# A change to a kernel

A Trainium2 kernel in raw Bass for eight cores. Each change is traced through the code before it is run; then its result is given, and at the end why.

## The inputs

From the reference program:

~~~python
D_MODEL = 1024
BATCH = 2
SEQ = 8192
DEPTH = 1
CHUNK = 64
N_LEFT_CHUNKS = 8
BAND = (N_LEFT_CHUNKS + 1) * CHUNK
MIX_WIDTH = D_MODEL
CONV_WIDTH = MIX_WIDTH // 2
ATTN_WIDTH = MIX_WIDTH - CONV_WIDTH
HEAD_DIM = 64
N_HEADS = ATTN_WIDTH // HEAD_DIM
CONV_KERNEL = 31
MAX_REL = 128
D_FF = 2816
FFN_CONV_KERNEL = 3
IN_COLS = 2 * CONV_WIDTH + 3 * ATTN_WIDTH
EPS = 1e-6
NEG_INF = -1e30
kernel_name = "chunk_causal_conformer_hybrid_block"
def setup_inputs(seed: int = 0) -> dict:
    key = jax.random.key(seed)
    ks = jax.random.split(key, 20)
    L = DEPTH
    nrm = jax.random.normal
    f32 = jnp.float32
    return {
        "x": nrm(ks[0], (BATCH, SEQ, D_MODEL), f32),
        "norm_mix_pre": 1.0 + 0.05 * nrm(ks[1], (L, D_MODEL), f32),
        "w_in": nrm(ks[2], (L, D_MODEL, IN_COLS), f32) * D_MODEL ** -0.5,
        "conv_dw_w": nrm(ks[3], (L, CONV_KERNEL, CONV_WIDTH), f32) * CONV_KERNEL ** -0.5,
        "conv_dw_b": 0.01 * nrm(ks[4], (L, CONV_WIDTH), f32),
        "conv_ln_g": 1.0 + 0.05 * nrm(ks[5], (L, CONV_WIDTH), f32),
        "conv_ln_b": 0.01 * nrm(ks[6], (L, CONV_WIDTH), f32),
        "rel_bias": 0.5 * nrm(ks[7], (L, N_HEADS, 2 * MAX_REL + 1), f32),
        "w_out": nrm(ks[8], (L, MIX_WIDTH, D_MODEL), f32) * MIX_WIDTH ** -0.5,
        "norm_mix_post": 1.0 + 0.05 * nrm(ks[9], (L, D_MODEL), f32),
        "norm_ffn_pre": 1.0 + 0.05 * nrm(ks[10], (L, D_MODEL), f32),
        "w_up": nrm(ks[11], (L, D_MODEL, 2 * D_FF), f32) * D_MODEL ** -0.5,
        "ffn_dw_w": nrm(ks[12], (L, FFN_CONV_KERNEL, 2 * D_FF), f32) * FFN_CONV_KERNEL ** -0.5,
        "ffn_dw_b": 0.01 * nrm(ks[13], (L, 2 * D_FF), f32),
        "w_down": nrm(ks[14], (L, D_FF, D_MODEL), f32) * D_FF ** -0.5,
        "norm_ffn_post": 1.0 + 0.05 * nrm(ks[15], (L, D_MODEL), f32),
    }
~~~

## The kernel

This version passes the check below. Parts that the changes do not touch are left out, as marked.

~~~python
import numpy as np
from contextlib import ExitStack
import concourse.bass as bass
import concourse.mybir as mybir
from concourse.bass_utils import run_bass_kernel_spmd
F32 = mybir.dt.float32
BF16 = mybir.dt.bfloat16
AF = mybir.ActivationFunctionType
ALU = mybir.AluOpType
D = 1024
NT = 21
NQ = 17
QC = NQ * 128
OWN = 2048
DFF = 2816
EPS = 1e-6
NB = 53200
GR = 128
FINE, FINE_END = 9216, 12288
NH = 260
NO = 257
class Sched:
    def __init__(self, nc, es):
        self.nc = nc
        self.es = es
        self.eng = {"pe": nc.tensor, "act": nc.scalar, "dve": nc.vector,
                    "pool": nc.gpsimd, "sp": nc.sync}
        self.sem = {e: es.enter_context(nc.semaphore("s_" + e)) for e in self.eng}
        self.cnt = {e: 0 for e in self.eng}
        self.known = {e: {} for e in self.eng}
        self.wr = {}
        self.rd = {}
# ... lines 33 to 35 left out
        self.cache = {}
        self.ninst = {e: 0 for e in self.eng}
    def cells(self, ap):
        if isinstance(ap, (str, tuple)):
# ... lines 40 to 48 left out
        off = (int(ap.offset) * esz) % row
        free = sorted([(s * esz, n) for s, n in dims[1:] if n > 1 and s != 0], reverse=True)
        runs = []
        def walk(o, d):
            span = sum(s * (n - 1) for s, n in d) + esz
            full = esz
            for s, n in d:
                full *= n
            if not d or full * 2 >= span or span <= 2 * GR:
                runs.append((o, o + span))
                return
            s, n = d[0]
            for i in range(n):
                walk(o + i * s, d[1:])
# ... lines 63 to 65 left out
        for a, b in runs:
            if name != "ps" and FINE <= a < b <= FINE_END:
                out.update(range(-b // 4, -a // 4))
                continue
            for c in range(a // g, (b - 1) // g + 1):
                out.add(("ps", c) if name == "ps" else c)
        out = list(out)
        self.cache[key] = out
        return out
    def _need(self, e, tok, out):
        if tok is None:
            return
        sem, name, val, peng = tok
        if peng == "pe" and e == "pe":
            return
        if self.known[e].get(name, 0) >= val:
            return
        cur = out.get(name)
        if cur is None or cur[2] < val:
            out[name] = tok
    def _emit_waits(self, e, need):
        kn = self.known[e]
        for name, tok in need.items():
            if kn.get(name, 0) >= tok[2]:
                continue
            self.eng[e].wait_ge(tok[0], tok[2])
            kn[name] = tok[2]
            for n, v in self.snap.get((name, tok[2]), {}).items():
                if kn.get(n, 0) < v:
                    kn[n] = v
    def _deps(self, e, rc, wc, extra=None):
# ... lines 97 to 99 left out
        for c in rc:
            self._need(e, self.wr.get(c), need)
            if isinstance(c, tuple) and c[0] == "ps":
                for t in self.rd.get(c, {}).values():
                    if t[3] != e:
# ... lines 105 to 110 left out
    def _record(self, tok, rc, wc):
        for c in rc:
            r = self.rd.get(c)
            if r is None:
                r = self.rd[c] = {}
            cur = r.get(tok[1])
            if cur is None or cur[2] < tok[2]:
                r[tok[1]] = tok
        for c in wc:
            self.wr[c] = tok
            self.rd[c] = {}
    def _cl(self, aps):
        out = []
        for a in aps:
            out += self.cells(a)
        return out
    def op(self, e, fn, reads=(), writes=()):
        rc, wc = self._cl(reads), self._cl(writes)
        self._deps(e, rc, wc)
        ins = fn(self.eng[e])
        self.cnt[e] += 1
        ins.then_inc(self.sem[e], 1)
        tok = (self.sem[e], "s_" + e, self.cnt[e], e)
        self.snap[(tok[1], tok[2])] = dict(self.known[e])
        self._record(tok, rc, wc)
        self.ninst[e] += 1
    def mm(self, fn, reads=(), writes=(), last=True):
        e = "pe"
        rc, wc = self._cl(reads), self._cl(writes)
        self._deps(e, rc, wc)
        ins = fn(self.eng[e])
        self.ninst[e] += 1
        tok = (self.sem[e], "s_pe", self.cnt[e] + 1, e)
        if last:
            self.cnt[e] += 1
            ins.then_inc(self.sem[e], 1)
            self.snap[(tok[1], tok[2])] = dict(self.known[e])
        self._record(tok, rc, wc)
    def dma(self, q, slot, fn, reads=(), writes=()):
        if slot not in self.dsem:
            self.dsem[slot] = [self.es.enter_context(self.nc.semaphore("d_" + slot)), 0]
        rc, wc = self._cl(reads), self._cl(writes)
        self._deps(q, rc, wc, self.dlast.get(slot))
        ins = fn(self.eng[q])
        ds = self.dsem[slot]
        ins.then_inc(ds[0], 16)
        ds[1] += 16
        tok = (ds[0], "d_" + slot, ds[1], None)
        self.dlast[slot] = tok
        self.snap[(tok[1], tok[2])] = dict(self.known[q])
        self._record(tok, rc, wc)
def cat(*lists):
    out = []
    for l in lists:
        out += list(l)
    return out
def build_program():
    nc = bass.Bass("TRN2", target_bir_lowering=False)
    dr = lambda name, shape, dt=F32, kind="ExternalInput": nc.dram_tensor(name, shape, dt, kind=kind).ap()
    xw = dr("xw", [NT * 128, D])
    flag_d = dr("flag", [128, 1])
    w_in_d = dr("w_in", [D, 2560])
    w_out_d = dr("w_out", [D, D])
    w_up_d = dr("w_up", [D, 2 * DFF])
    w_down_d = dr("w_down", [DFF, D])
    gvec_d = dr("gvec", [4, D])
    wsh_d = dr("wsh", [128, 1280])
    mexp_d = dr("mexp", [128, 128])
    smat_d = dr("smat", [128, 128])
    cvt_d = dr("cvt", [128, 40])
    fdw_d = dr("fdw", [128, 44 * 4])
    biasT_d = dr("biasT", [8, 128, 640])
    ident_d = dr("ident", [128, 128])
    out_d = dr("out", [OWN, D], F32, "ExternalOutput")
    h1s = nc.dram_tensor("h1s", [OWN, D], F32).ap()
    scr1 = nc.dram_tensor("scr1", [4, 128, 8, NH], BF16).ap()
    scr2 = nc.dram_tensor("scr2", [4, 8, 128, NO], F32).ap()
    with ExitStack() as es:
        S = Sched(nc, es)
        big = es.enter_context(nc.sbuf_tensor("big", [128, NB], F32))
        PS = es.enter_context(nc.psum_tensor("ps", [128, 8, 512], F32))
        def view(off, shape, dt):
            n = int(np.prod(shape))
            nb = n * (4 if dt == F32 else 2)
            assert off % 4 == 0 and nb % 4 == 0 and off + nb <= NB * 4, (off, nb)
            ap = big[:, off // 4:(off + nb) // 4]
            if dt != F32:
                ap = ap.bitcast(dt)
            if len(shape) == 2:
                ap = ap.rearrange("p (a b) -> p a b", a=shape[0])
            elif len(shape) == 3:
                ap = ap.rearrange("p (a b c) -> p a b c", a=shape[0], b=shape[1])
            return ap
        ident_f = view(0, [128], F32)
        ident_b = view(512, [128], BF16)
        smat = view(768, [128], BF16)
        gbA = view(1024, [1024], F32)
        gbB = view(5120, [1024], F32)
        cvt = view(9216, [40], F32)
        fdw = view(9600, [44, 4], F32)
        flag = view(10304, [1], F32)
        nh1 = view(10308, [1], F32)
        rden = view(10312, [8], F32)
        stat = view(10344, [448], F32)
        stat_i = [0]
        def newstat():
            i = stat_i[0]
            stat_i[0] += 1
            assert stat_i[0] <= 448
            return stat[:, i:i + 1]
        E = view(12288, [8, 1024], BF16)
        kT = view(28672, [4, 13 * 128], BF16)
        V1 = view(41984, [13, 8, 65], BF16)
        qT = [view(55552 + i * 4096, [4, 512], BF16) for i in range(2)]
        qh = view(63744, [4, 32], BF16)
        pT_ring = [view(64000 + i * 2048, [2, 512], BF16) for i in range(3)]
        attn_tok = view(70144, [4, 512], BF16)
        T = [view(64000 + i * 5120, [20, 16, 8], BF16) for i in range(4)]
        hin = view(84480, [4, 8, NH], BF16)
        conv_outT = view(74240, [4, OWN], BF16)
        attn_outT = view(90752, [4, OWN], BF16)
        attn_h = view(107136, [4, 32], BF16)
        conv_h = view(12264, [4, 2], BF16)
        hglu = view(108160, [4, 8, NH], BF16)
        cf = [view(108160 + i * 8320, [8, NO], F32) for i in range(4)]
        zst = [view(108160 + i * 8320, [8 * NO], F32) for i in range(4)]
        mvr = [view(142080 + i * 1152, [NO], F32) for i in range(2)]
        cb_ring = [view(144384 + i * 1152, [2, NO], BF16) for i in range(3)]
        csq_ring = [view(147840 + i * 1152, [2, NO], BF16) for i in range(3)]
        cs2 = [view(142080 + i * 4224, [8 * NO], BF16) for i in range(2)]
        etmp = [view(o, [640], F32) for o in (101120, 103680, 60032)]
        uT = {2: view(124800, [8, 512], BF16), 1: view(132992, [8, 128], BF16), 0: view(135040, [8, 512], BF16)}
        for i in range(3):
            uT[3 + i] = view(176256 + i * 8192, [8, 512], BF16)
        W_qkv = view(151680, [8, 1536], BF16)
        wsh = view(200832, [160, 8], BF16)
        mexp = view(203392, [16, 8], BF16)
        W_glu = view(12288, [8, 1024], BF16)
        xring = [view((28672, 64000)[i // 4] + i % 4 * 4096, [1024], F32) for i in range(8)]
        ubr = [view(45056 + i * 2048, [1024], BF16) for i in range(4)]
        sigr = [view(53248 + i * 2048, [512], F32) for i in range(2)]
        junk1 = view(57344, [1024], BF16)
        wst = [view(84480 + i * 4096, [1024], F32) for i in range(5)]
        W_out = view(151680, [8, 1024], BF16)
        xt4 = [view(168064 + i * 4096, [1024], F32) for i in range(3)]
        h1r4 = [view(180352 + i * 4096, [1024], F32) for i in range(4)]
        ub4 = [view((196736, 198784, 202880)[i], [1024], BF16) for i in range(3)]
        junk4 = view(200832, [1024], BF16)
        u2T = view(12288, [8, 2052], BF16)
        W_down = view(45184, [22, 1024], BF16)
        act = view(90240, [22, 1024], BF16)
        NRING, PF = 8, 6
        wring = [view(135296 + i * 2048, [8, 128], BF16) for i in range(NRING)]
        tA = [view(151680 + i * 4224, [1026], F32) for i in range(3)]
        tB = view(164352, [1024], F32)
        h1f = [view(168448 + i * 4096, [1024], F32) for i in range(2)]
        ot = [view(176640 + i * 4096, [1024], F32) for i in range(2)]
        junkF = view(184832, [1024], BF16)
        xsb = [view(186880 + i * 4224, [1026], F32) for i in range(2)]
        w_in_v = w_in_d.rearrange("(k p) c -> p k c", p=128)
        slot_of = lambda w: 12 if w == 0 else (w - 1) % 12
        psb = lambda b: PS[:, b, :]
        psb16 = lambda b: PS[:, b, :].bitcast(BF16)
        ring_i = [0]
        def nbank(n=6):
            i = ring_i[0] % n
            ring_i[0] += 1
            return i
        def rstd_from(ssq, out, n_feat, m=128):
            tmp = newstat()
            S.op("pool", lambda e: e.tensor_scalar(out=tmp[0:m, :], in0=ssq[0:m, :], scalar1=1.0 / n_feat, scalar2=EPS, op0=ALU.mult, op1=ALU.add),
                 [ssq], [tmp])
            S.op("pool", lambda e: e.tensor_tensor(out=out[0:m, :], in0=tmp[0:m, :], in1=nh1[0:m, :], op=ALU.pow), [tmp, nh1], [out])
        order = [5, 6, 7, 8, 4] + list(range(9, 21)) + [0, 1, 2, 3]
        pos = {w: i for i, w in enumerate(order)}
        grp_of = lambda w: 0 if w < 4 else (1 if w == 4 else 2 + (w - 5) // 4)
        g0_of = {0: 0, 1: 4, 2: 5, 3: 9, 4: 13, 5: 17}
        def x_dma(w, after=()):
            i = pos[w] % 8
            S.dma("sp", "xt%d" % i, lambda e: e.dma_start(out=xring[i], in_=xw[w * 128:(w + 1) * 128, :]), after, [xring[i]])
        def s1a(w):
            xt, ub = xring[pos[w] % 8], ubr[pos[w] % 4]
            ssq, r = newstat(), newstat()
            S.op("act", lambda e: e.activation(out=junk1, in_=xt, func=AF.Square, accum_out=ssq), [xt], [junk1, ssq])
            rstd_from(ssq, r, D)
            S.op("dve", lambda e: e.scalar_tensor_tensor(out=ub, in0=xt, scalar=r, in1=gbA, op0=ALU.mult, op1=ALU.mult),
                 [xt, r, gbA], [ub])
        def s1b(w):
            ub = ubr[pos[w] % 4]
            pt = psb16(6 + pos[w] % 2)
            for k in range(8):
                S.mm(lambda e, k=k: e.transpose(out=pt[:, k * 128:(k + 1) * 128], in_=ub[:, k * 128:(k + 1) * 128], identity=ident_b),
                     [ub[:, k * 128:(k + 1) * 128], ident_b], [pt], last=(k == 7))
        def s1c(w):
            pt = psb16(6 + pos[w] % 2)
            g = grp_of(w)
            j = w - g0_of[g]
            dst = uT[g][:, :, j * 128:(j + 1) * 128]
            S.op("act", lambda e: e.copy(out=dst, in_=pt.rearrange("p (k t) -> p k t", k=8)), [pt], [dst])
        S.op("pool", lambda e: e.memset(nh1, -0.5), [], [nh1])
        def wg_dma(k):
            S.dma("sp", "wg%d" % (k % 5), lambda e: e.dma_start(out=wst[k % 5], in_=w_in_v[:, k, 0:1024]), [], [wst[k % 5]])
        def wg_cast(k):
            S.op("dve", lambda e: e.tensor_copy(out=W_glu[:, k, :], in_=wst[k % 5]), [wst[k % 5]], [W_glu[:, k, :]])
        x_dma(order[0])
        S.dma("sp", "c_g0", lambda e: e.dma_start(out=gbA, in_=gvec_d[0:1, :].partition_broadcast(128)), [], [gbA])
        for w in order[1:4]:
            x_dma(w)
        S.dma("act", "c_id", lambda e: e.dma_start(out=ident_f, in_=ident_d), [], [ident_f])
        warm = newstat()
        S.op("act", lambda e: e.activation(out=warm, in_=nh1, func=AF.Square), [nh1], [warm])
        for k in range(5):
            wg_dma(k)
        S.op("dve", lambda e: e.tensor_copy(out=ident_b, in_=ident_f), [ident_f], [ident_b])
        for w in order[:4]:
            s1a(w)
        for w in order[:4]:
            s1b(w)
            s1c(w)
        for k in range(8):
            if k == 7:
                s1a(order[4])
            wg_cast(k)
            if k < 3:
                wg_dma(5 + k)
            if 1 <= k < 5:
                x_dma(order[3 + k])
        s1a(order[5])
        S.dma("act", "c_flag", lambda e: e.dma_start(out=flag, in_=flag_d), [], [flag])
        S.dma("act", "c_cvt", lambda e: e.dma_start(out=cvt, in_=cvt_d), [], [cvt])
        S.dma("act", "c_fdw", lambda e: e.dma_start(out=fdw, in_=fdw_d.rearrange("p (a b) -> p a b", a=44)), [], [fdw])
        for w in order[8:12]:
            x_dma(w)
        nxt = [12, 6, 6, 0]
        def adv_dma():
            if nxt[0] < len(order):
                x_dma(order[nxt[0]])
                nxt[0] += 1
        def adv_a():
            if nxt[1] < len(order):
                s1a(order[nxt[1]])
                nxt[1] += 1
        def hookfn(lim):
            def f():
                if nxt[2] < lim:
                    w = order[nxt[2]]
                    nxt[2] += 1
                    s1b(w)
                    s1c(w)
                    adv_a()
                    adv_dma()
                    if nxt[3] < 8:
                        k = nxt[3]
                        nxt[3] += 1
                        S.dma("pool", "wq%d" % k, lambda e: e.dma_start(out=W_qkv[:, k, :], in_=w_in_v[:, k, 1024:2560]), [], [W_qkv[:, k, :]])
            return f
        def glu(g, hook, first=False):
            lo = 96 if g == 1 else 0
            N = 32 if g == 1 else 512
            n0 = 0 if g == 1 else 4 + 64 * (g - 2)
            nn = N // 8
            rhs = lambda k: uT[g][:, k, lo:lo + N]
            def fin(c, bg, bv):
                sg = sigr[c % 2][:, :N]
                S.op("act", lambda e: e.activation(out=sg, in_=psb(bg)[:, :N], func=AF.Sigmoid), [psb(bg)], [sg])
                dst = hglu[:, c, :, n0:n0 + nn]
                S.op("dve", lambda e: e.tensor_tensor(out=dst, in0=psb(bv)[:, :N].rearrange("p (n s) -> p s n", s=8),
                                                      in1=sg.rearrange("p (n s) -> p s n", s=8), op=ALU.mult), [psb(bv), sg], [dst])
            def blk(col, b, ks):
                for k in ks:
                    S.mm(lambda e, k=k: e.matmul(psb(b)[:, :N], lhsT=W_glu[:, k, col:col + 128], rhs=rhs(k), start=(k == 0), stop=(k == 7)),
                         [W_glu[:, k, col:col + 128], rhs(k)], [psb(b)], last=(k == 7))
            cols = [((4 + c) * 128, c * 128) for c in range(4)]
            if first:
                banks = [nbank() for _ in range(6)]
                for k in range(8):
                    for j in range(6):
                        blk(cols[j // 2][j % 2], banks[j], [k])
                for w in order[4:6]:
                    s1b(w)
                for c in range(3):
                    fin(c, banks[2 * c], banks[2 * c + 1])
                for w in order[4:6]:
                    s1c(w)
                    adv_a()
                    adv_dma()
                cs_ = [3]
            else:
                cs_ = [0, 1, 2, 3]
            for c in cs_:
                bg, bv = nbank(), nbank()
                blk(cols[c][0], bg, range(8))
                if g != 1:
                    hook()
                blk(cols[c][1], bv, range(8))
                fin(c, bg, bv)
                if c % 2 == 0 or g == 1:
                    hook()
                if g == 5:
                    S.dma("sp", "hst%d" % c, lambda e, c=c: e.dma_start(out=scr1[c], in_=hglu[:, c, :, :]), [hglu[:, c, :, :]], [("scr1", c)])
                    S.dma("sp", "hld%d" % c, lambda e, c=c: e.dma_start(
                        out=hin[:, c, :, :], in_=scr1[c].rearrange("(b c) s n -> (c s) b n", c=16)), [("scr1", c)], [hin[:, c, :, :]])
        def build_T(cc):
            dst = T[cc % 4]
            S.op("dve", lambda e: e.tensor_tensor(out=dst, in0=wsh[:, cc * 20:(cc + 1) * 20, :].unsqueeze(2).to_broadcast([128, 20, 16, 8]),
                                                  in1=mexp.unsqueeze(1).to_broadcast([128, 20, 16, 8]), op=ALU.mult), [wsh, mexp], [dst])
        glu(2, hookfn(9), first=True)
        S.dma("pool", "c_wsh", lambda e: e.dma_start(out=wsh, in_=wsh_d.rearrange("p (a b) -> p a b", b=8)), [], [wsh])
        S.dma("pool", "c_mexp", lambda e: e.dma_start(out=mexp, in_=mexp_d.rearrange("p (a b) -> p a b", b=8)), [], [mexp])
        S.dma("pool", "c_smat", lambda e: e.dma_start(out=smat, in_=smat_d), [], [smat])
        glu(1, hookfn(9))
        while nxt[2] < 9:
            hookfn(9)()
        glu(3, hookfn(13))
        while nxt[2] < 13:
            hookfn(13)()
        glu(4, hookfn(17))
        while nxt[2] < 17:
            hookfn(17)()
        for h in range(3):
            S.dma("sp", "et%d" % h, lambda e, h=h: e.dma_start(out=etmp[h], in_=biasT_d[h]), [], [etmp[h]])
        glu(5, hookfn(21))
        while nxt[2] < 21:
            hookfn(21)()
        S.op("pool", lambda e: e.memset(V1[:, :, :, 64:65], 1.0), [], [V1])
        for a, b in ((0, 4), (12, 13)):
            S.op("pool", lambda e, a=a, b=b: e.tensor_scalar(out=V1[:, a:b, :, 64:65], in0=V1[:, a:b, :, 64:65], scalar1=flag, scalar2=1e-30,
                                                             op0=ALU.mult, op1=ALU.max), [V1[:, a:b, :, 64:65], flag], [V1[:, a:b, :, 64:65]])
        def build_E(h):
            et = etmp[h % 3]
            S.op("act", lambda e: e.activation(out=E[:, h, 0:640], in_=et, func=AF.Exp), [et], [E[:, h, 0:640]])
            if h + 3 < 8:
                S.dma("sp", "et%d" % (h % 3), lambda e: e.dma_start(out=et, in_=biasT_d[h + 3]), [], [et])
        def copy_E(h):
            S.op("dve", lambda e: e.tensor_copy(out=E[:, h, 640:1024], in_=E[:, h, 0:384]), [E[:, h, 0:384]], [E[:, h, 640:1024]])
        flip = [0, "alt", False]
        pend = []
        tick = [0]
        gen_i = [0]
        def evac(dst, src, eng=None):
            if eng is None:
                eng = ("dve", "act")[flip[0] % 2] if flip[1] == "alt" else flip[1]
                flip[0] += 1
            def go():
                if eng == "act":
                    S.op("act", lambda e: e.copy(out=dst, in_=src), [src], [dst])
                else:
                    S.op("dve", lambda e: e.tensor_copy(out=dst, in_=src), [src], [dst])
            if flip[2]:
                pend.append((4 + gen_i[0] % 2, go, tick[0]))
            else:
                go()
        def flush(age=0):
            while pend and pend[0][2] <= tick[0] - age:
                pend.pop(0)[1]()
        def proj(g, lo, N, col, bank):
            b = bank()
            for k in range(8):
                S.mm(lambda e, k=k: e.matmul(psb(b)[:, :N], lhsT=W_qkv[:, k, col:col + 128], rhs=uT[g][:, k, lo:lo + N], start=(k == 0), stop=(k == 7)),
                     [W_qkv[:, k, col:col + 128], uT[g][:, k, lo:lo + N]], [psb(b)], last=(k == 7))
            return b
        def qkv(g, bank, eng=None):
            nt = 1 if g == 1 else 4
            N = nt * 128
            w0 = g0_of[g]
            for c in range(4):
                b = proj(g, 0, N, 512 + c * 128, bank)
                if g == 0:
                    evac(kT[:, c, 12 * 128:13 * 128], psb(b)[:, 0:128], eng)
                    evac(kT[:, c, 0:384], psb(b)[:, 128:512], eng)
                else:
                    s = slot_of(w0) * 128
                    evac(kT[:, c, s:s + N], psb(b)[:, :N], eng)
                yield
            if g >= 1:
                for c in range(4):
                    if g == 1:
                        b = proj(g, 96, 32, c * 128, bank)
                        evac(qh[:, c, :], psb(b)[:, :32], eng)
                    else:
                        b = proj(g, 0, 512, c * 128, bank)
                        evac(qT[g % 2][:, c, :], psb(b)[:, :], eng)
                    yield
            if g == 4:
                S.op("pool", lambda e: e.memset(V1[:, 0:4, :, 64:65], 1.0), [], [V1[:, 0:4, :, 64:65]])
            for j in range(nt):
                b = bank()
                for k in range(8):
                    S.mm(lambda e, k=k: e.matmul(psb(b), lhsT=uT[g][:, k, j * 128:(j + 1) * 128], rhs=W_qkv[:, k, 1024:1536], start=(k == 0), stop=(k == 7)),
                         [W_qkv[:, k, 1024:1536], uT[g][:, k, j * 128:(j + 1) * 128]], [psb(b)], last=(k == 7))
                evac(V1[:, slot_of(w0 + j), :, 0:64], psb(b).rearrange("p (h d) -> p h d", h=8), eng)
                yield
        QL = 32
# ... lines 504 to 506 left out
        def halo_score(hp):
            px = pT_h[hp % 2]
            for hh in range(2):
                b = nbank()
                p0 = hh * 64
                for j in range(5):
                    kk = slot_of(4 - j) * 128
                    S.mm(lambda e, b=b, p0=p0, j=j, kk=kk: e.matmul(
                        psb(b)[:, j * QL:(j + 1) * QL], lhsT=kT[p0:p0 + 64, hp, kk:kk + 128], rhs=qh[p0:p0 + 64, hp, :],
                        start=(j == 0), stop=(j == 4), skip_group_check=True),
                         [kT[:, hp, kk:kk + 128], qh[:, hp, :]], [psb(b)], last=(j == 4))
                pxh = px[:, hh * 5 * QL:(hh + 1) * 5 * QL]
                S.op("act", lambda e, b=b, pxh=pxh: e.activation(out=pxh, in_=psb(b)[:, 0:5 * QL], func=AF.Exp, scale=0.125), [psb(b)], [px])
# ... lines 520 to 522 left out
        def halo_av(hp):
            b = nbank()
            px = pT_h[hp % 2]
            for hh in range(2):
                h = 2 * hp + hh
                for j in range(5):
                    S.mm(lambda e, hh=hh, h=h, j=j, b=b: e.matmul(
                        psb(b)[0:QL, hh * 65:hh * 65 + 65], lhsT=px[:, (hh * 5 + j) * QL:(hh * 5 + j + 1) * QL], rhs=V1[:, slot_of(4 - j), h, :],
                        start=(hh == 0 and j == 0), stop=(hh == 1 and j == 4), skip_group_check=True),
                         [px, V1[:, slot_of(4 - j), h, :]], [psb(b)], last=(j == 4 and hh == 1))
            ov = psb(b)[0:QL, 0:130].rearrange("p (h d) -> p h d", h=2)
            rd = rdh[0:QL, :]
            S.op("dve", lambda e: e.reciprocal(out=rd.unsqueeze(2), in_=ov[:, :, 64:65]), [psb(b)], [rd])
            dst = htok[0:QL, 2 * hp * 64:(2 * hp + 2) * 64]
            S.op("dve", lambda e: e.tensor_tensor(out=dst.rearrange("p (h d) -> p h d", h=2), in0=ov[:, :, 0:64],
                                                  in1=rd.unsqueeze(2).to_broadcast([QL, 2, 64]), op=ALU.mult), [psb(b), rd], [dst])
        def halo_out():
            b = nbank()
            for c in range(4):
                S.mm(lambda e, c=c: e.transpose(out=psb16(b)[:, c * QL:(c + 1) * QL], in_=htok[0:QL, c * 128:(c + 1) * 128],
                                                identity=ident_b[0:QL, 0:QL]), [htok, ident_b], [psb(b)], last=(c == 3))
            dst = attn_h
            S.op("dve", lambda e: e.tensor_copy(out=dst, in_=psb16(b)[:, 0:4 * QL].rearrange("p (c t) -> p c t", c=4)), [psb(b)], [dst])
        hcount = 0
        e_at = {3: 0, 5: 1, 7: 2, 11: 3, 13: 4, 15: 5, 17: 6, 19: 7}
        for g in (0, 1, 2):
            for _ in qkv(g, nbank):
                hcount += 1
                if hcount % 2 == 0 and hcount <= 8:
                    build_T(hcount // 2 - 1)
                if hcount in e_at:
# ... lines 554 to 561 left out
        def conv_stats(u):
            for j in range(2):
                blk = 2 * u + j
                for bank, src in ((6, cb_ring[u % 3]), (7, csq_ring[u % 3])):
                    S.mm(lambda e, bank=bank, src=src, j=j: e.matmul(psb(bank)[:, :NO], lhsT=smat, rhs=src[:, j, :], start=(blk == 0), stop=(blk == 31)),
                         [smat, src[:, j, :]], [psb(bank)], last=(j == 1))
        for u in range(16):
            cc = u // 4
            pr = u % 3
            for j in range(2):
                bl = (2 * u + j) % 8
                bt = (2 * u + j) % 4
                for m in range(5):
                    S.mm(lambda e, j=j, bl=bl, bt=bt, m=m: e.matmul(
                        PS[:, 2 * pr + j, (m // 4):NO], lhsT=T[u // 2 % 4][:, bt * 5 + m, :, :].rearrange("p c r -> p (c r)"),
                        rhs=hin[:, cc, bl, (3 - m if m < 4 else 0):(3 - m + NO if m < 4 else NO - 1)], start=(m == 0), stop=(m == 4)),
                         [T[u // 2 % 4][:, bt * 5 + m, :, :], hin[:, cc, bl, :]], [psb(2 * pr + j)], last=(j == 1 and m == 4))
            pp = PS[:, 2 * pr:2 * pr + 2, 0:NO]
            c2 = cf[cc][:, 2 * u % 8:2 * u % 8 + 2, :]
            S.op("dve", lambda e: e.tensor_tensor(out=c2, in0=pp, in1=cvt[:, 2 * u:2 * u + 2].unsqueeze(2).to_broadcast([128, 2, NO]), op=ALU.add),
                 [pp, cvt], [c2])
            for j in range(2):
                S.op("act", lambda e, j=j: e.activation(out=csq_ring[u % 3][:, j, :], in_=PS[:, 2 * pr + j, 0:NO], func=AF.Square,
                                                        bias=cvt[:, 2 * u + j:2 * u + j + 1]), [psb(2 * pr + j), cvt], [csq_ring[u % 3][:, j, :]])
            S.op("dve", lambda e: e.tensor_copy(out=cb_ring[u % 3], in_=c2), [c2], [cb_ring[u % 3]])
            if u % 2 == 1 and u // 2 + 4 < 8:
                build_T(u // 2 + 4)
            if u >= 2:
# ... lines 590 to 601 left out
        def center(q):
            z = cf[q // 2][:, 4 * (q % 2):4 * (q % 2) + 4, :]
            S.op("dve", lambda e: e.tensor_tensor(out=z, in0=z, in1=mean.unsqueeze(1).to_broadcast([128, 4, NO]), op=ALU.subtract), [z, mean], [z])
        def scale(q):
            z = cf[q // 2][:, 4 * (q % 2):4 * (q % 2) + 4, :]
            S.op("dve", lambda e: e.tensor_tensor(out=z, in0=z, in1=rstdv.unsqueeze(1).to_broadcast([128, 4, NO]), op=ALU.mult), [z, rstdv], [z])
        def z_store(cc):
            S.dma("sp", "cst%d" % cc, lambda e: e.dma_start(out=scr2[cc].rearrange("b q n -> q b n"), in_=cf[cc]),
                  [cf[cc]], [("scr2", cc)])
        def z_load(cc):
            S.dma("sp", "cld%d" % cc, lambda e: e.dma_start(out=zst[cc].rearrange("p (r n) -> p r n", r=8),
                                                            in_=scr2[cc].rearrange("b (c r) n -> (b c) r n", r=8)),
                  [("scr2", cc)], [zst[cc]])
        def silu(cc):
            for q in range(2):
                S.op("act", lambda e, q=q: e.activation(out=cs2[cc % 2][:, 4 * NO * q:4 * NO * (q + 1)], in_=zst[cc][:, 4 * NO * q:4 * NO * (q + 1)], func=AF.Silu,
                                                        scale=cvt[:, 32 + cc:33 + cc], bias=cvt[:, 36 + cc:37 + cc]),
                     [zst[cc], cvt], [cs2[cc % 2]])
        def reorder(cc):
            cv = cs2[cc % 2].rearrange("p (r n) -> p r n", r=8)
            for q in range(2):
                S.op("dve", lambda e, q=q: e.tensor_copy(out=conv_outT[:, cc, 1024 * q:1024 * (q + 1)].rearrange("p (n r) -> p n r", r=8),
                                                         in_=cv[:, :, 1 + 128 * q:129 + 128 * q].rearrange("p r n -> p n r")),
                     [cs2[cc % 2]], [conv_outT[:, cc, 1024 * q:1024 * (q + 1)]])
            S.op("dve", lambda e: e.tensor_copy(out=conv_h[:, cc, :].unsqueeze(2), in_=cv[:, 6:8, 0:1]), [cs2[cc % 2]], [conv_h[:, cc, :]])
        def silu_all():
            silu(0)
            silu(1)
            fill_now[0](2, "dve")
            reorder(0)
            for cc in range(1, 4):
                if cc < 3:
                    silu(cc + 1)
                fill_now[0](2, "dve")
                reorder(cc)
        hooks, late_hooks = {}, {}
        fill_now = [None]
        def at(step, f, *a, late=False):
            (late_hooks if late else hooks).setdefault(step, []).append(lambda: f(*a))
        CSTEP = [0, 1, 2, 3, 5, 6, 7, 8, 10, 11, 12, 13, 15, 16, 17, 18]
        for q in range(8):
            at(CSTEP[2 * q], center, q, late=True)
            at(CSTEP[2 * q + 1], scale, q, late=True)
        SIL = 32
        AGE = 2
# ... lines 647 to 652 left out
        def gbank():
            gen_i[0] += 1
            b = 4 + gen_i[0] % 2
            while any(x[0] == b for x in pend):
                pend.pop(0)[1]()
            return b
        PACKS = [(4, [(0, 0, 1), (5, 1, 3)]), (3, [(1, 0, 2), (6, 2, 2)]), (2, [(2, 0, 3), (7, 3, 1)]), (1, [(3, 0, 4)]), (0, [(4, 0, 4)])]
        atok = lambda h: attn_tok[:, :, h * 64:(h + 1) * 64]
        def atok_out(g, c, b=None):
            if b is None:
                b = gbank()
            for n in range(4):
                S.mm(lambda e, n=n: e.transpose(out=psb16(b)[:, n * 128:(n + 1) * 128], in_=attn_tok[:, n, c * 128:(c + 1) * 128], identity=ident_b),
                     [attn_tok[:, n, c * 128:(c + 1) * 128], ident_b], [psb(b)], last=(n == 3))
            dst = attn_outT[:, c, 512 * (g - 2):512 * (g - 1)]
            pend.append((b, lambda: S.op("dve", lambda e: e.tensor_copy(out=dst, in_=psb16(b)[:, 0:512]),
                                         [psb(b)], [dst]), tick[0]))
        def attention(g, filler, per, s0):
            for hp in range(4 if g < 5 else 3):
# ... lines 672 to 674 left out
            def fill(n, mode="act" if g == 2 else "alt"):
                flip[1], flip[2] = mode, True
                for _ in range(n):
                    next(filler, None)
                flip[2] = False
            fill_now[0] = fill
            def score(si):
# ... lines 682 to 684 left out
                for hh in range(2):
                    p0 = hh * 64
                    o_ = 0
                    for x, (j, i0, ni) in enumerate(segs):
                        kk = slot_of(n0 - 4 + j) * 128
                        S.mm(lambda e, hh=hh, p0=p0, kk=kk, o_=o_, i0=i0, ni=ni, x=x: e.matmul(
                            pp[:, hh, o_:o_ + ni * 128], lhsT=kT[p0:p0 + 64, hp, kk:kk + 128], rhs=qT[g % 2][p0:p0 + 64, hp, i0 * 128:(i0 + ni) * 128],
                            start=(x == 0), stop=(x == len(segs) - 1), skip_group_check=True),
                             [kT[:, hp, kk:kk + 128], qT[g % 2][:, hp, i0 * 128:(i0 + ni) * 128]], [pp[:, hh, :]],
                             last=(hh == 1 and x == len(segs) - 1))
                        o_ += ni * 128
            def av(si):
# ... lines 697 to 699 left out
                for hh in range(2):
                    h = 2 * hp + hh
                    x = 0
                    for (j, i0, ni) in segs:
                        for i in range(i0, i0 + ni):
                            S.mm(lambda e, hh=hh, h=h, x=x, i=i, j=j: e.matmul(
                                obank[hh][:, i * 65:i * 65 + 65], lhsT=pT[:, hh, x * 128:(x + 1) * 128], rhs=V1[:, slot_of(n0 - 4 + j), h, :],
                                start=(pk == 0 and x == 0), stop=(pk == 4 and x == 3), skip_group_check=True),
                                 [pT[:, hh, x * 128:(x + 1) * 128], V1[:, slot_of(n0 - 4 + j), h, :]], [obank[hh]], last=(x == 3))
                            x += 1
                if pk == 4:
                    ov = PS[:, 6:8, 0:260].rearrange("p h (n d) -> p h n d", n=4)
                    rd = rden.rearrange("p (h n) -> p h n", h=2).unsqueeze(3)
                    S.op("dve", lambda e: e.reciprocal(out=rd, in_=ov[:, :, :, 64:65]), obank, [rden])
                    dst = attn_tok[:, :, 2 * hp * 64:(2 * hp + 2) * 64]
                    S.op("dve", lambda e: e.tensor_tensor(out=dst.rearrange("p n (h d) -> p h n d", h=2), in0=ov[:, :, :, 0:64],
                                                          in1=rd.to_broadcast([128, 2, 4, 64]), op=ALU.mult), cat(obank, [rden]), [dst])
            score(0)
            score(1)
# ... lines 719 to 740 left out
        def per_a(si):
            return 3 if si < 0 else (1 if si % 2 == 0 else 0)
        def per_b(si):
            return 1 if si in (2, 5, 8, 11) else 0
        def per_c(si):
            return 1 if si >= 0 and si % 5 != 0 and si < 16 else 0
        attention(2, qkv(3, gbank), per_a, 0)
        attention(3, qkv(4, gbank), per_b, 20)
        attention(4, qkv(5, gbank), per_c, 40)
        w_out_v = w_out_d.rearrange("(k p) c -> p k c", p=128)
        for k in range(8):
            S.dma("pool", "wo%d" % k, lambda e, k=k: e.dma_start(out=W_out[:, k, :], in_=w_out_v[:, k, :]), [], [W_out[:, k, :]])
        S.dma("act", "c_g2", lambda e: e.dma_start(out=gbA, in_=gvec_d[2:3, :].partition_broadcast(128)), [], [gbA])
        S.dma("act", "c_g1", lambda e: e.dma_start(out=gbB, in_=gvec_d[1:2, :].partition_broadcast(128)), [], [gbB])
        attention(5, iter(()), lambda si: 0, 60)
        assert not hooks and not late_hooks
        w_up_v = w_up_d.rearrange("(k p) c -> p k c", p=128)
        w_down_v = w_down_d.rearrange("(f p) c -> p f c", p=128)
        seq = [(H, j, iv) for H in range(2) for j in range(22) for iv in range(2)]
        def load_wup(si):
            H, j, iv = seq[si]
            cbk = (22 + j) if iv else j
            sl = si % NRING
            S.dma("pool", "wup%d" % sl, lambda e: e.dma_start(out=wring[sl], in_=w_up_v[:, :, cbk * 128:(cbk + 1) * 128]), [], [wring[sl]])
        pair = lambda i: 2 * ((i + 1) % 3)
        rows = lambda i: 128 if i else 2
        def a4_s0(i):
            xt, m = xt4[i % 3], rows(i)
            src_x = xw[640 + 128 * (i - 1):640 + 128 * i, :] if i else xw[638:640, :]
            S.dma("sp", "xu%d" % (i % 3), lambda e: e.dma_start(out=xt[0:m, :], in_=src_x), [], [xt])
            for half in range(2):
                bk = pair(i) + half
                for k in range(8):
                    if i:
                        src = (conv_outT if k < 4 else attn_outT)[:, k % 4, 128 * (i - 1):128 * i]
                    else:
                        src = conv_h[:, k, :] if k < 4 else attn_h[:, k - 4, QL - 2:QL]
                    S.mm(lambda e, k=k, half=half, src=src, bk=bk: e.matmul(psb(bk)[0:m, :], lhsT=src, rhs=W_out[:, k, half * 512:(half + 1) * 512],
                                                                            start=(k == 0), stop=(k == 7)),
                         [src, W_out[:, k, half * 512:(half + 1) * 512]], [psb(bk)], last=(k == 7))
# ... lines 781 to 793 left out
        def a4_s2(i):
            m = rows(i)
            h1, ub = h1r4[i % 4][0:m, :], ub4[i % 3][0:m, :]
            if i >= 1:
                S.dma("sp", "h1w%d" % (i % 4), lambda e: e.dma_start(out=h1s[(i - 1) * 128:i * 128, :], in_=h1), [h1], [("h1s", i - 1)])
            ssq, r = newstat(), newstat()
            S.op("act", lambda e: e.activation(out=junk4[0:m, :], in_=h1, func=AF.Square, accum_out=ssq[0:m, :]), [h1], [junk4, ssq])
            rstd_from(ssq, r, D, m)
            S.op("dve", lambda e: e.scalar_tensor_tensor(out=ub, in0=h1, scalar=r[0:m, :], in1=gbA[0:m, :], op0=ALU.mult, op1=ALU.mult), [h1, r, gbA], [ub])
        def a4_s2b(i):
            m = rows(i)
            ub = ub4[i % 3][0:m, :]
            pt = psb16(6 + i % 2)
            for k in range(8):
                S.mm(lambda e, k=k: e.transpose(out=pt[:, k * 128:k * 128 + m], in_=ub[:, k * 128:(k + 1) * 128], identity=ident_b[0:m, 0:m]),
                     [ub, ident_b], [pt], last=(k == 7))
        def a4_s3(i):
            pt = psb16(6 + i % 2)
            ptv = pt.rearrange("p (k t) -> p k t", k=8)
            if i >= 1:
                dst = u2T[:, :, 2 + 128 * (i - 1):2 + 128 * i]
                S.op("act", lambda e: e.copy(out=dst, in_=ptv), [pt], [("u2", i)])
            else:
                S.op("act", lambda e: e.activation(out=u2T[:, :, 0:2], in_=ptv[:, :, 0:2], func=AF.Identity, scale=flag), [pt, flag], [u2T, ("u2", 0)])
        def a4_iter(t):
            if 0 <= t - 6 < NQ:
                a4_s3(t - 6)
            if 0 <= t - 5 < NQ:
                a4_s2b(t - 5)
            if 0 <= t - 3 < NQ:
                a4_s2(t - 3)
            if 0 <= t - 1 < NQ:
                a4_s1(t - 1)
            if t < NQ:
                a4_s0(t)
# ... lines 829 to 837 left out
        PU = [PS[:, 3 * i:3 * i + 3, :] for i in range(2)]
        PD = PS[:, 6:8, :]
# ... lines 840 to 851 left out
                S.dma("sp", "h1r%d" % (tile % 2), lambda e: e.dma_start(out=hr, in_=h1s[tile * 128:(tile + 1) * 128, :]), [("h1s", tile)], [hr])
# ... lines 853 to 860 left out
                S.dma("sp", "ow%d" % (tile % 2), lambda e: e.dma_start(out=out_d[tile * 128:(tile + 1) * 128, :], in_=oo), [oo], [("out", tile)])
# ... lines 862 to 924 left out
_CACHE = {}
# ... lines 926 to 943 left out
    cvt = np.ascontiguousarray(np.concatenate([cw] + [np.asarray(inp[k], f32)[0].reshape(4, 128).T for k in ("conv_ln_g", "conv_ln_b")], axis=1))
    fd = np.concatenate([np.asarray(inp["ffn_dw_w"], f32)[0], np.asarray(inp["ffn_dw_b"], f32)], axis=0)
    fdw = np.ascontiguousarray(fd.reshape(4, 44, 128).transpose(2, 1, 0)).reshape(128, 176)
# ... lines 947 to 981 left out
~~~

## The check

Each version is built for the chip and then run in the instruction-level simulator with its race detector on. The run must end, and the outputs must be finite and agree with the reference within bounds. A version can fail by a data race, a semaphore race, a deadlock, NaN or inf, wrong values, a read of memory that it has not written, or a refusal by the build. The simulator fills memory that was never written with NaN and refuses most reads of bytes that still belong to an earlier tile.

## Change 1, to the kernel above

~~~diff
--- before.py
+++ after.py
@@ -250,7 +250,7 @@
         ubr = [view(45056 + i * 2048, [1024], BF16) for i in range(4)]
         sigr = [view(53248 + i * 2048, [512], F32) for i in range(2)]
         junk1 = view(57344, [1024], BF16)
-        wst = [view(84480 + i * 4096, [1024], F32) for i in range(5)]
+        wst = [view(o, [1024], F32) for o in (84480, 88576, 92672, 96768, 100864, 80384, 143232, 147328)]
         W_out = view(151680, [8, 1024], BF16)
         xt4 = [view(168064 + i * 4096, [1024], F32) for i in range(3)]
         h1r4 = [view(180352 + i * 4096, [1024], F32) for i in range(4)]
@@ -281,7 +281,7 @@
             S.op("pool", lambda e: e.tensor_scalar(out=tmp[0:m, :], in0=ssq[0:m, :], scalar1=1.0 / n_feat, scalar2=EPS, op0=ALU.mult, op1=ALU.add),
                  [ssq], [tmp])
             S.op("pool", lambda e: e.tensor_tensor(out=out[0:m, :], in0=tmp[0:m, :], in1=nh1[0:m, :], op=ALU.pow), [tmp, nh1], [out])
-        order = [5, 6, 7, 8, 4] + list(range(9, 21)) + [0, 1, 2, 3]
+        order = [5, 6, 7, 8, 9, 10, 11, 12, 4] + list(range(13, 21)) + [0, 1, 2, 3]
         pos = {w: i for i, w in enumerate(order)}
         grp_of = lambda w: 0 if w < 4 else (1 if w == 4 else 2 + (w - 5) // 4)
         g0_of = {0: 0, 1: 4, 2: 5, 3: 9, 4: 13, 5: 17}
@@ -309,39 +309,55 @@
             S.op("act", lambda e: e.copy(out=dst, in_=pt.rearrange("p (k t) -> p k t", k=8)), [pt], [dst])
         S.op("pool", lambda e: e.memset(nh1, -0.5), [], [nh1])
         def wg_dma(k):
-            S.dma("sp", "wg%d" % (k % 5), lambda e: e.dma_start(out=wst[k % 5], in_=w_in_v[:, k, 0:1024]), [], [wst[k % 5]])
+            S.dma("sp", "wg%d" % k, lambda e: e.dma_start(out=wst[k], in_=w_in_v[:, k, 0:1024]), [], [wst[k]])
         def wg_cast(k):
-            S.op("dve", lambda e: e.tensor_copy(out=W_glu[:, k, :], in_=wst[k % 5]), [wst[k % 5]], [W_glu[:, k, :]])
-        x_dma(order[0])
-        S.dma("sp", "c_g0", lambda e: e.dma_start(out=gbA, in_=gvec_d[0:1, :].partition_broadcast(128)), [], [gbA])
-        for w in order[1:4]:
+            S.op("dve", lambda e: e.tensor_copy(out=W_glu[:, k, :], in_=wst[k]), [wst[k]], [W_glu[:, k, :]])
+        gcols = [((4 + c) * 128, c * 128) for c in range(4)]
+        fbanks = list(range(6))
+        def glu_first(ks, part):
+            c0, N = ((0, 256), (256, 256), (0, 512))[part]
+            for k in ks:
+                for j in range(6):
+                    col = gcols[j // 2][j % 2]
+                    b = fbanks[j]
+                    S.mm(lambda e, k=k, b=b, col=col: e.matmul(psb(b)[:, c0:c0 + N], lhsT=W_glu[:, k, col:col + 128], rhs=uT[2][:, k, c0:c0 + N],
+                                                               start=(k == 0 and part == 0), stop=(k == 7), skip_group_check=True),
+                         [W_glu[:, k, col:col + 128], uT[2][:, k, c0:c0 + N]], [psb(b)], last=(k == 7))
+        S.dma("act", "c_g0", lambda e: e.dma_start(out=gbA, in_=gvec_d[0:1, :].partition_broadcast(128)), [], [gbA])
+        for w in order[:4]:
             x_dma(w)
         S.dma("act", "c_id", lambda e: e.dma_start(out=ident_f, in_=ident_d), [], [ident_f])
         warm = newstat()
         S.op("act", lambda e: e.activation(out=warm, in_=nh1, func=AF.Square), [nh1], [warm])
-        for k in range(5):
+        for k in range(8):
             wg_dma(k)
+        for w in order[4:8]:
+            x_dma(w)
         S.op("dve", lambda e: e.tensor_copy(out=ident_b, in_=ident_f), [ident_f], [ident_b])
-        for w in order[:4]:
-            s1a(w)
-        for w in order[:4]:
-            s1b(w)
-            s1c(w)
-        for k in range(8):
-            if k == 7:
-                s1a(order[4])
+        s1a(order[0])
+        s1b(order[0])
+        s1a(order[1])
+        s1c(order[0])
+        s1b(order[1])
+        s1a(order[2])
+        s1c(order[1])
+        wg_cast(0)
+        s1a(order[3])
+        glu_first(range(3), 0)
+        s1b(order[2])
+        s1c(order[2])
+        for k in range(1, 4):
             wg_cast(k)
-            if k < 3:
-                wg_dma(5 + k)
-            if 1 <= k < 5:
-                x_dma(order[3 + k])
-        s1a(order[5])
-        S.dma("act", "c_flag", lambda e: e.dma_start(out=flag, in_=flag_d), [], [flag])
-        S.dma("act", "c_cvt", lambda e: e.dma_start(out=cvt, in_=cvt_d), [], [cvt])
-        S.dma("act", "c_fdw", lambda e: e.dma_start(out=fdw, in_=fdw_d.rearrange("p (a b) -> p a b", a=44)), [], [fdw])
+        s1b(order[3])
+        s1c(order[3])
+        glu_first(range(3), 1)
+        for k in range(4, 8):
+            wg_cast(k)
+        glu_first(range(3, 8), 2)
+        s1a(order[4])
         for w in order[8:12]:
             x_dma(w)
-        nxt = [12, 6, 6, 0]
+        nxt = [12, 8, 4, 0]
         def adv_dma():
             if nxt[0] < len(order):
                 x_dma(order[nxt[0]])
@@ -380,20 +396,17 @@
                 for k in ks:
                     S.mm(lambda e, k=k: e.matmul(psb(b)[:, :N], lhsT=W_glu[:, k, col:col + 128], rhs=rhs(k), start=(k == 0), stop=(k == 7)),
                          [W_glu[:, k, col:col + 128], rhs(k)], [psb(b)], last=(k == 7))
-            cols = [((4 + c) * 128, c * 128) for c in range(4)]
+            cols = gcols
             if first:
-                banks = [nbank() for _ in range(6)]
-                for k in range(8):
-                    for j in range(6):
-                        blk(cols[j // 2][j % 2], banks[j], [k])
-                for w in order[4:6]:
-                    s1b(w)
-                for c in range(3):
-                    fin(c, banks[2 * c], banks[2 * c + 1])
-                for w in order[4:6]:
-                    s1c(w)
-                    adv_a()
-                    adv_dma()
+                fin(0, 0, 1)
+                fin(1, 2, 3)
+                s1a(order[5])
+                fin(2, 4, 5)
+                for w in order[6:8]:
+                    s1a(w)
+                S.dma("act", "c_flag", lambda e: e.dma_start(out=flag, in_=flag_d), [], [flag])
+                S.dma("act", "c_cvt", lambda e: e.dma_start(out=cvt, in_=cvt_d), [], [cvt])
+                S.dma("act", "c_fdw", lambda e: e.dma_start(out=fdw, in_=fdw_d.rearrange("p (a b) -> p a b", a=44)), [], [fdw])
                 cs_ = [3]
             else:
                 cs_ = [0, 1, 2, 3]
@@ -414,16 +427,16 @@
             dst = T[cc % 4]
             S.op("dve", lambda e: e.tensor_tensor(out=dst, in0=wsh[:, cc * 20:(cc + 1) * 20, :].unsqueeze(2).to_broadcast([128, 20, 16, 8]),
                                                   in1=mexp.unsqueeze(1).to_broadcast([128, 20, 16, 8]), op=ALU.mult), [wsh, mexp], [dst])
-        glu(2, hookfn(9), first=True)
+        glu(2, hookfn(8), first=True)
         S.dma("pool", "c_wsh", lambda e: e.dma_start(out=wsh, in_=wsh_d.rearrange("p (a b) -> p a b", b=8)), [], [wsh])
         S.dma("pool", "c_mexp", lambda e: e.dma_start(out=mexp, in_=mexp_d.rearrange("p (a b) -> p a b", b=8)), [], [mexp])
         S.dma("pool", "c_smat", lambda e: e.dma_start(out=smat, in_=smat_d), [], [smat])
-        glu(1, hookfn(9))
-        while nxt[2] < 9:
-            hookfn(9)()
+        while nxt[2] < 8:
+            hookfn(8)()
         glu(3, hookfn(13))
         while nxt[2] < 13:
             hookfn(13)()
+        glu(1, hookfn(13))
         glu(4, hookfn(17))
         while nxt[2] < 17:
             hookfn(17)()
~~~

### Trace

1. The hunks in the diff's order.
 - Hunk 1: `wst` goes from 5 slots to 8, at bytes 84480, 88576, 92672, 96768, 100864, 80384, 143232 and 147328.
 - Hunk 2: `order` becomes 5..12, 4, 13..20, 0..3, which changes `pos`, the `xring`/`ubr` slots and the banks 6/7 picked by `pos[w] % 2`.
 - Hunk 3: `wg_dma`/`wg_cast` use one slot and one semaphore per k. `glu_first` is new, on banks 0..5 with half-bank parts. The start sequence is interleaved anew, the constant loads move, and `nxt` becomes `[12, 8, 4, 0]`.
 - Hunk 4: the `first` branch of `glu` loses its matmuls, `s1b`/`s1c` and its `adv_a`/`adv_dma` calls. It now has three `fin` calls and three `s1a` calls.
 - Hunk 5: the limit of the first `glu` is 8, and `glu(1, ...)` moves behind `glu(3, ...)`.

2. Does a new `wst` slot lie over live bytes?
 - Slots 0..4 cover 84480 to 104960. Slot 5 covers 80384 to 84480. Slots 6 and 7 cover 143232 to 151424.
 - The last xring slot is 64000 + 3·4096 = 76288 and ends at 80384, so it meets slot 5 exactly.
 - `hglu` is 108160 to 124800, `uT[2]` ends at 132992, `uT[1]` at 135040, and `uT[0]` is 135040 to 143232. `W_qkv` starts at 151680.
 - Later users (`hin`, `etmp`, `mvr`, `conv_outT`) share bytes with the slots, but every access is passed as an AP to `cells`, so the old casts order them. No overlap is live in the start phase.

3. Are the half-bank groups sound in PSUM?
 - Part 0 issues k=0 with `start=(k == 0 and part == 0)` on columns 0:256. The Trainium skill's PSUM page says that this clears the bits of the whole 2 KiB bank for the quadrants written.
 - Part 1 at k=0 has start false on columns 256:512. The bits there are clear, so it overwrites and sets them, and k=1,2 add.
 - Part 2 adds k=3..7 over 512 columns, with every bit set.
 - Between the parts only `s1b` writes PSUM, in banks 6 and 7. The flags therefore give the sum over k=0..7 once each, provided that the operands are valid.

4. Can a non-incrementing matmul leave a waiter stuck?
 - `last=(k == 7)` is false throughout part 0. Before it, `s1b(order[0])` and `s1b(order[1])` bring `cnt["pe"]` to 2, so part 0 records the token `s_pe` = 3.
 - The next increment is the last transpose of `s1b(order[2])`, which raises it to 3. That transpose needs `ub` from `s1a(order[2])`, already ahead on DVE, and bank 6 read by `s1c(order[0])`, already ahead on ACT.
 - Any later DVE waiter for 3 can be met. Part 1 records 5, met by the first k=7 matmul of part 2, which needs only casts already queued. No cycle appears.

5. Are both operands of part 0 written before it reads them? The emitted sequence is:
 `s1c(order[1])`, `wg_cast(0)`, `s1a(order[3])`, `glu_first(range(3), 0)`, `s1b(order[2])`, `s1c(order[2])`, then `for k in range(1, 4): wg_cast(k)`.
 - The moving side reads `uT[2][:, k, 0:256]`, windows 5 and 6, written by `s1c(order[0])` and `s1c(order[1])`. Those are in place.
 - The stationary side reads `W_glu[:, k, col:col + 128]` for k = 0, 1 and 2. `wg_cast(0)` has been emitted and writes `W_glu[:, 0, :]`, bytes 12288 to 14336.
 - For k=1 the bytes are 14336 to 16384, and for k=2 they are 16384 to 18432. Their only writer in this phase is `wg_cast`, and `wg_cast(1)` and `wg_cast(2)` come after the call.

6. Could something else have filled or ordered those bytes?
 - `E` and `u2T` share base 12288 but are first written much later. `conv_h` starts at 12264 and ends at 12280. `stat` is 10344 to 12136. Xring slots start at 28672. No earlier access touches 14336 to 18432.
 - In `_deps`, `self._need(e, self.wr.get(c), need)` receives None for these cells, and `_need` returns at `if tok is None`. No wait for the weights is emitted, since a dependency is only found on an already recorded writer.
 - The PE consequently reaches the k=1 matmul of `fbanks[0]` after k=0 and loads weights never written.

7. Could a late PE see the cast anyway, making it a race?
 - `wg_cast(1)` writes cells that part 0 recorded in `rd` with `s_pe` = 3, an ordinary write-after-read dependency. Part of `_deps` is left out, so its loop over `wc` is not visible.
 - If it emits that wait, the cast cannot start until `s1b(order[2])` is complete, which follows part 0 on PE. The read then precedes the write on every schedule. The readers list has no other evident purpose.

8. Does the bad value get repaired?
 - Part 1 runs after casts 1..3, so columns 256:512 are good. Part 2 adds k=3..7 onto columns 0:256 with start false and never recomputes k=1,2.
 - `fin(0, 0, 1)` would pass the poisoned banks to Sigmoid and the product. NaN would follow downstream if the read itself did not stop the run.

9. The remaining order changes.
 - `nxt[2]`=4 matches four finished transposes, and `s1a` of order[4..7] is emitted before the hooks of `glu(2)`.
 - `s1a(order[8])` in the first hook follows `s1b(order[4])`, which frees ubr slot 0. `x_dma(order[12])` follows `s1a(order[4])` on xring slot 4.
 - `glu(3)` needs windows 9..12 = order[4..7], finished at limit 8. `glu(1)` needs window 4 = order[8], finished before limit 13. `glu(4)` needs 13..16 = order[9..12], and `glu(5)` needs order[13..16] under limit 17. All are in time.
 - `ring_i` starts at 0, where six `nbank` calls would also leave it modulo 6. The c=3 block takes banks 0 and 1 after `fin(0, 0, 1)` was emitted, so its matmul waits.

10. Weighing. Slots, banks, groups and hooks close. The certain fault is that `glu_first(range(3), 0)` is emitted with only `wg_cast(0)` ahead of it, so the weights for k=1 and k=2 are read from SBUF that nothing has written. NaN in the outputs would be the sequel and a race is not the form, so the forecast is a read of never-written memory, at the second k of the first GLU part.

Verdict before the run: it reads memory that it has not written, or goes out of bounds (chance of passing: 3 in 100).

### Result

The version read memory that it had not written, or went out of bounds.

~~~text
RuntimeError: Attempt to read data for sbuf tensor big (id: 6) accessed memory that's uninitialized
~~~

## Trying a fix

Step 5 found this fault: the message's uninitialized bytes of tensor `big` are likely the k=1 slice of `W_glu`, loaded by `glu_first(range(3), 0)`. The casts for k=1 and k=2 must precede that call; moving them keeps the half-bank overlap.

~~~diff
--- before.py
+++ after.py
@@ -342,11 +342,11 @@
         s1a(order[2])
         s1c(order[1])
-        wg_cast(0)
+        for k in range(3):
+            wg_cast(k)
         s1a(order[3])
         glu_first(range(3), 0)
         s1b(order[2])
         s1c(order[2])
-        for k in range(1, 4):
-            wg_cast(k)
+        wg_cast(3)
         s1b(order[3])
         s1c(order[3])
~~~

Each k of part 0 now finds a recorded writer in `wr`, so PE waits for its cast; part 1 reads the same slices and part 2 follows casts 3 to 7. The moved casts need only their own loads, so they add no cycle. Each slice is cast once and no space or semaphore is added. The remaining risk is a hidden fault in the half-bank accumulation or the reordered windows; both closed in the trace. Chance of passing: 93 in 100.

The patched version passed the check.

The run confirms that with casts 1 and 2 moved ahead of `glu_first(range(3), 0)` the whole change passes; the patched version was not run on a chip. The patch cures the fault. The DVE work of `s1a(order[3])` now queues behind two more casts. Moving the call below the old cast loop would also supply the writers, at the cost of part 0's place ahead of `s1b(order[2])`.

## Why change 1 failed

The rule comes from the code. For an SBUF operand that is read, the printed lines emit a wait only for a recorded writer: without one, `self.wr.get(c)` gives None and `_need` returns at `if tok is None`. Issue order of the Python calls is therefore part of the kernel's correctness.

In the passing kernel all eight `wg_cast` calls preceded `glu(2, ..., first=True)`.

A chip would be harmed (not run). No wait orders the matmuls behind the casts, so they multiply leftover SBUF bytes. `glu_first(range(3, 8), 2)` only adds k=3..7 and never redoes k=1,2 of columns 0:256.

The trace in hindsight. The forecast was right. Step 5 decided it, by setting the emitted order of casts against the k range of the call; step 6 closed off any other writer. One remark is false: step 7 says that the readers list has no other evident purpose, but the printed part of `_deps` also walks `self.rd` for PSUM cells that are read, to order readers on different engines. The forecast does not rest on it. The recounts hold: bytes 14336 to 18432, `s_pe` tokens 3 and 5, slot ends 104960 and 151424. Step 7 rests on the left-out loop over `wc` in `_deps`, as it says. The failing result settles that the checker stops at a read and that NaN does not reach an output first. The "second k" of step 10 is likely but unnamed by the message. The pass of the patched version agrees with steps 2, 3, 4 and 9, which found slots, banks, groups and hooks sound.

To carry over. When a matmul group is split and interleaved with the casts that feed it, compare the k range of each call with the casts already issued above it, since this scheduler emits no wait for a read of SBUF bytes without a recorded writer.
